# A change to a kernel

A Trainium2 kernel in raw Bass. Each change is traced through the code before it is run; then its result is given, and at the end why.

## The inputs

From the reference program:

~~~python
D_MODEL = 1024
BATCH = 1
SEQ = 256
DEPTH = 2
DEC_BATCH = 8
DEC_SEQ = 4
PAST_LEN = 256
PAGE_SIZE = 128
HEAD_DIM = 64
N_HEADS_A = D_MODEL // HEAD_DIM
MOBA_BLOCK = 256
MOBA_TOPK = 3
MOBA_QCHUNK = 128
DIL_GROUPS = ((128, 1), (512, 4), (2048, 16))
N_GROUPS_B = len(DIL_GROUPS)
N_HEADS_B = D_MODEL // (2 * HEAD_DIM)
W_MAX = max(w for w, _ in DIL_GROUPS)
ROT_DIM = HEAD_DIM // 4
ROPE_THETA = 500000.0
ATTN_SCALE = HEAD_DIM ** -0.5
D_FF = 2816
N_EXPERTS = 8
TOP_K = 2
D_FF_EXPERT = 3584
MOE_BLOCK = 128
N_A_LAYERS = DEPTH // 2
N_B_LAYERS = DEPTH - N_A_LAYERS
N_DENSE = (DEPTH + 1) // 2
N_MOE = DEPTH // 2
RMS_EPS = 1e-6
kernel_name = 'yoco_moba_dilated_moe_step'
~~~

The reference program's inputs, by name, type and shape:

~~~text
x_prompt: float32 [1, 256, 1024]
x_sample: float32 [8, 4, 1024]
cache_a_k: float32 [1, 20, 128, 16, 64]
cache_a_v: float32 [1, 20, 128, 16, 64]
cache_b_k: float32 [8, 256, 8, 64]
cache_b_v: float32 [8, 256, 8, 64]
page_table: int32 [8, 2]
norm_attn_a: float32 [1, 1024]
w_qkv_a: float32 [1, 1024, 3072]
qnorm_a: float32 [1, 64]
knorm_a: float32 [1, 64]
w_o_a: float32 [1, 1024, 1024]
norm_kv_b: float32 [1024]
w_kv_b: float32 [1024, 1024]
knorm_b: float32 [64]
norm_attn_b: float32 [1, 1024]
w_q_b: float32 [1, 1024, 1536]
qnorm_b: float32 [1, 64]
w_o_b: float32 [1, 512, 1024]
norm_ffn: float32 [2, 1024]
w_gu_dense: float32 [1, 1024, 5632]
w_down_dense: float32 [1, 2816, 1024]
w_router: float32 [1, 1024, 8]
w_gu_moe: float32 [1, 8, 1024, 7168]
w_down_moe: float32 [1, 8, 3584, 1024]
~~~

## The kernel

This version passes the check below. Parts that the changes do not touch are left out, as marked.

~~~python
import concourse.bass as bass
from concourse import mybir
from contextlib import ExitStack
F32 = mybir.dt.float32
F32R = mybir.dt.float32r
I32 = mybir.dt.int32
ALU = mybir.AluOpType
ACT = mybir.ActivationFunctionType
AXX = mybir.AxisListType.X
AXXY = mybir.AxisListType.XY
P = 128
D = 1024
# ... lines 13 to 48 left out
for _name, _n in (("ident", P), ("headsum", 32), ("headspread", P), ("featsum", P), ("cos", T), ("sin", T), ("before", P),
# ... lines 50 to 63 left out
def unit_jobs(units):
    jobs, of = [], []
    for kind, i in units:
        of.append(list(range(len(jobs), len(jobs) + (2 if kind == P_ else 1))))
        jobs += [(kind, 2 * i), (kind, 2 * i + 1)] if kind == P_ else [(kind, i)]
    return jobs, of
def build_program(nc, io):
    ctx = ExitStack()
    with ctx:
# ... lines 73 to 75 left out
        def sem(name):
            if name not in named:
                named[name] = ctx.enter_context(nc.semaphore(name))
            return named[name]
# ... lines 80 to 94 left out
        def con(name, rows=P):
            a, b = CONST[name]
            return cst[0:rows, a:b]
# ... lines 98 to 112 left out
        def attention(tag, nh, ng, nmask, off):
            b = dict(tag=tag, nh=nh, ng=ng, nj=nh // 2, nq=ng * nh // 2, w=nh * DH)
            b["units"], b["ps"] = off["units"], off["ps"]
            b["jobs"], b["of"] = unit_jobs(off["units"])
# ... lines 117 to 134 left out
            b["qblk"] = at(f"qblk_{tag}", off["qblk"], [P, ng * 4 * b["qrow"] + 32])
            b["p"] = at(f"p_{tag}", off["p"], [P, b["ps"], ng, 384])
# ... lines 137 to 159 left out
        A["score_banks"], A["pt_banks"], A["pv_banks"], A["s_bank"] = (0, 1, 7, 5), (2,), (3, 4), 6
        B["score_banks"], B["pt_banks"], B["pv_banks"], B["s_bank"] = (0, 1, 2, 5, 7), (3,), (4,), 6
        V_BANKS = (4, 6)
        def score_unit(b, k, g):
            t = next(i for i, js in enumerate(b["of"]) if k in js)
            first, n = b["of"][t][0], len(b["of"][t])
            return b["ng"] * first + n * g + k - first
        def score_bank(b, k, g):
            return b["score_banks"][score_unit(b, k, g) % len(b["score_banks"])]
        def masked_place(b, unit):
            return next(b["ng"] * k + g + 1 for k in range(len(b["jobs"])) for g in range(b["ng"]) if score_unit(b, k, g) == unit)
        def pt_bank(b, k):
            return ps[b["pt_banks"][k % len(b["pt_banks"])]]
        def pv_out(b, j):
            return ps[b["pv_banks"][j % len(b["pv_banks"])]][:, 0:SEQ]
# ... lines 175 to 178 left out
        def job_at(b, k):
            return b["jobs"][k] if 0 <= k < len(b["jobs"]) else ("", 0)
        def exped_count(b, k):
            return sum(2 if kind == P_ else 1 for kind, _ in b["jobs"][:k + 1])
        def scored_count(b, k):
            return b["ng"] * (k + 1)
        def sample_scored(b, z):
            return scored_count(b, b["jobs"].index((S_, z)))
# ... lines 187 to 227 left out
        psum = ctx.enter_context(nc.psum_tensor("psum", [P, 8, 512], F32))
        ps = [psum[:, i, :] for i in range(8)]
# ... lines 230 to 306 left out
        def key_load(eng, b, n, pages=None):
# ... lines 308 to 328 left out
        def query_block(eng, copy, b, gr):
            tg, nj, ng, groups = b["tag"], b["nj"], b["ng"], b["nj"] // 4
# ... lines 331 to 335 left out
            for g in range(ng):
# ... lines 337 to 434 left out
        def _(eng):
# ... lines 436 to 442 left out
            def cosine(b, r):
                eng.wait_ge(sem(f"gained_{b['tag']}"), r + 1)
                nc.gpsimd.tensor_tensor(b["dest"][r], b["gained"][r % 4], con("cos"), ALU.mult).then_inc(sem(f"waved_{b['tag']}"), 1)
            def sine(b, r):
                eng.wait_ge(sem(f"shuffled_{b['tag']}"), r + 1)
                nc.gpsimd.tensor_tensor(sq[:, 5 + r % 3], sq[:, 5 + r % 3], con("sin"), ALU.mult).then_inc(sem(f"waved_{b['tag']}"), 1)
# ... lines 449 to 459 left out
            def store_values(b, out):
                eng.wait_ge(sem(f"vtok_done_{b['tag']}"), b["nj"])
# ... lines 462 to 508 left out
            for i in range(NBLK + 1):
                eng.dma_start(whole(h_rows, i), zeros[:, :, :].rearrange("p r d -> p (r d)")).then_inc(sem("cleared"), 16)
            for i in range(NE, NBLK):
                eng.dma_start(whole(o_rows, i), zeros[:, :, :].rearrange("p r d -> p (r d)")).then_inc(sem("cleared"), 16)
            norm_add("norm_b", KD - 1)
            eng.wait_ge(sem("added_dn"), KD)
            eng.wait_ge(sem("out_stored"), 16)
            eng.wait_ge(sem("cleared"), 16 * (NBLK + 1 + OVER))
            eng.dma_start(B["mask"][:, :], io["mask_b"]).then_inc(sem("mask_loaded_b"), 16)
            for r in range(B["nrot"]):
                cosine(B, r)
                sine(B, r)
                if r == 12:
                    store_keys(B, io["bk"])
            eng.wait_ge(sem("gained_b"), B["nrot"])
            clear_queries(B)
            for n in (3, 4, 0, 1, 2):
                value_load(B, n)
            query_block(eng, nc.gpsimd.tensor_copy, B, 0)
            eng.wait_ge(sem("qblk_b"), 2)
            eng.wait_ge(pieces_split, B["pieces"] + (B["nrot"] + B["nv"]) // 2 + 2)
            new_keys(eng, nc.gpsimd.tensor_copy, B, 0)
            eng.wait_ge(sem("new_keys_b"), 1)
            eng.wait_ge(sem("normed_b"), B["nv"])
            eng.wait_ge(sem("spread_b"), B["nrot"])
            clear_probabilities(B)
            eng.wait_ge(sem("sblk_cleared"), 2)
            eng.wait_ge(pieces_used, PRE - SPL + 1)
            for n in (5, 6):
                value_load(B, n)
            def add_groups(k):
                kind, u = B["jobs"][k]
                p, w, tg = B["p"][:, k % B["ps"]], 384 if kind == P_ else T, "groups_added_b" if kind == P_ else "sample_groups_added_b"
                eng.wait_ge(sem("exped_b"), exped_count(B, k))
                for g in range(1, GB):
                    if g >= 2:
                        eng.wait_ge(sem("group_step"), (GB - 2) * k + g - 1)
                    ins = nc.gpsimd.tensor_tensor(p[:, 0, 0:w], p[:, 0, 0:w], p[:, g, 0:w], ALU.add)
                    ins.then_inc(sem("group_step" if g < GB - 1 else tg), 1)
            z1 = B["jobs"].index((S_, 1))
            z0 = B["jobs"].index((S_, 0))
            for k in range(len(B["jobs"])):
                if k == z0:
                    new_keys(eng, nc.gpsimd.tensor_copy, B, 1)
                    eng.wait_ge(sem("new_keys_b"), 2)
                    query_block(eng, nc.gpsimd.tensor_copy, B, 1)
                    eng.wait_ge(sem("qblk_b"), 3)
                add_groups(k)
                if k == z1 + 1:
                    for n in range(B["vring"], 2 * B["nj"]):
                        value_load(B, n)
            store_values(B, io["bv"])
            for k in range(1, KD):
                if k == 1:
                    eng.wait_ge(sem("norm_squared"), ROW_SQ + 1)
                else:
                    eng.wait_ge(sem("norm_added"), ROW_ADD + k - 1)
                eng.wait_ge(sem("norm_squared"), ROW_SQ + k + 1)
                nc.gpsimd.tensor_tensor(sq[:, 0], sq[:, 0], sq[:, k], ALU.add).then_inc(sem("norm_added"), 1)
            eng.wait_ge(sem("rows_ready"), 6)
            eng.wait_ge(sem("route_ready"), 2)
            for c in range(3):
                w = TB[c][1]
                for i in range(2):
                    nc.gpsimd.indirect_dma_start(h_flat, bass.IndirectOffsetOnAxis(ap=rowi[0:w, i, c:c + 1], axis=0),
                                                 htok[0:w, c, :], None).then_inc(sem("rows_moved"), 16)
            eng.wait_ge(sem("rows_moved"), 96)
            eng.wait_ge(sem("last_stored"), 16)
            for i in range(2):
                for c, (t0, w) in enumerate(TB):
                    nc.gpsimd.indirect_dma_start(mixed[i][0:w, c, :], None, o_flat,
                                                 bass.IndirectOffsetOnAxis(ap=rowi[0:w, 2 + i, c:c + 1], axis=0)).then_inc(sem("rows_moved"), 16)
            for b in "ab":
                eng.wait_ge(sem(f"k_stored_{b}"), 32)
                eng.wait_ge(sem(f"v_stored_{b}"), 32)
        @block.tensor
        def _(eng):
            eng.wait_ge(sem("warm_ready"), 1)
            for i in range(WARM):
                nc.tensor.matmul(ps[1 if i else 6][:, :], warm[:, 0:P], warm[:, :], start=True, stop=True)
# ... lines 589 to 594 stand in the diff
                else:
                    eng.wait_ge(sem("norm_squared"), k - POOL_SQ + 1)
                ins = nc.tensor.matmul(ps[7][:, 0:T], con("featsum"), sq[:, k], start=k == 0, stop=k == KD - 1)
                if k == KD - 1:
                    ins.then_inc(sem("norm_summed"), 1)
            def norm_total(tag, added):
                eng.wait_ge(sem("norm_added"), added)
                nc.tensor.matmul(ps[NORM_BANK[tag]][:, 0:T], con("featsum"), sq[:, 0], start=True, stop=True).then_inc(sem("norm_summed"), 1)
            def first_tile():
                eng.wait_ge(hi_ready, 1)
                for k in range(KD):
                    eng.wait_ge(sem("norm_lo_ready"), norm_count("norm_a", k))
                    nc.tensor.matmul(ps[0][:, 0:T], whi[:, 0, 2 * k * P:2 * k * P + P], hh[:, k], start=k == 0, stop=False)
                    nc.tensor.matmul(ps[0][:, 0:T], whi[:, 0, 2 * k * P:2 * k * P + P], hl[:, k], start=False, stop=False)
                take(0)
                for k in range(KD):
                    ins = nc.tensor.matmul(ps[0][:, 0:T], wlo[:, 0, 2 * k * P:2 * k * P + P], hh[:, k], start=False, stop=k == KD - 1)
                ins.then_inc(tile_sem(tiles_a, 0), 1)
                eng.wait_ge(sem("const_loaded"), 32)
            def project(b, tiles, sources):
                nrot, nt = b["nrot"], b["nrot"] + b["nv"]
                fresh = set()
                for m in range(nt + 2):
                    if m == 0 and b is A:
                        first_tile()
                        fresh.add("norm_a")
                    elif m < nt:
                        if m % 2 == 0:
                            take(b["pieces"] + m // 2)
                        if m >= 4:
                            if m - 4 < nrot:
                                eng.wait_ge(sem(f"gained_{b['tag']}"), m - 3)
                            else:
                                eng.wait_ge(sem(f"normed_{b['tag']}"), m - 3 - nrot)
                        elif b is B:
                            eng.wait_ge(sem("added_dn"), m + 5)
                        name, xh, xl = sources(m)
                        piece = b["pieces"] + m // 2
                        for k in range(KD):
                            if name not in fresh:
                                eng.wait_ge(sem("norm_lo_ready"), norm_count(name, k))
                            c = (k * 2 + m % 2) * P
                            ins = three(ps[m % 4][:, 0:T], whi[:, piece % SPL, c:c + P], wlo[:, piece % SPL, c:c + P],
                                        xh[:, k], xl[:, k], k == 0, k == KD - 1)
                        fresh.add(name)
                        ins.then_inc(tile_sem(tiles, m), 1)
                        if m == 1 and b is B:
                            norm_total("norm_b", 2 * KD - 2)
                    if m % 4 == 0 and 1 <= m // 4 <= nrot // 4:
                        g = m // 4 - 1
                        eng.wait_ge(sem(f"tile_squared_{b['tag']}"), m)
                        if g >= 1:
                            eng.wait_ge(sem(f"head_step_{b['tag']}"), floored_count(g - 1))
                        for c in range(4):
                            ins = nc.tensor.matmul(ps[4][32 * c:32 * c + 32, 0:T], con("headsum"), sq[:, (4 * g + c) % 5], start=True, stop=True)
                        ins.then_inc(sem(f"head_summed_{b['tag']}"), 1)
                    if m % 2 == 1 and 0 <= m - 7 < nrot:
                        r = m - 7
                        eng.wait_ge(sem(f"head_step_{b['tag']}"), factor_count(r // 4))
                        if r >= 2:
                            eng.wait_ge(sem(f"finished_{b['tag']}"), r)
                        for i, bank in enumerate((ps[5], ps[7])):
                            c = 32 * ((r + i) % 4)
                            nc.tensor.matmul(bank[:, 0:T], cst[c:c + 32, slice(*CONST["headspread"])], b["rs"][c:c + 32, 1], start=True, stop=True)\
                                .then_inc(sem(f"spread_{b['tag']}"), 1)
                    if nrot + 2 <= m < nt:
                        turn_values(b, m - nrot - 2)
            def turn_values(b, v):
                tg = b["tag"]
                eng.wait_ge(sem(f"normed_{tg}"), v + 1)
                if v < 2:
                    eng.wait_ge(sem(f"head_step_{tg}"), floored_count(3))
                else:
                    eng.wait_ge(sem(f"vtok_done_{tg}"), v - 1)
                for t0, n in TB:
                    ins = nc.tensor.transpose(ps[V_BANKS[v % 2]][0:n, t0:t0 + P], b["vT"][:, v, t0:t0 + n], con("ident"))
                ins.then_inc(sem(f"vtok_turned_{tg}"), 1)
            def attend(b):
                tg, nj, ng = b["tag"], b["nj"], b["ng"]
                nt = b["nrot"] + b["nv"]
                out_bank = ps[b["s_bank"]]
                def bank_free(k, g):
                    u, ring = score_unit(b, k, g), len(b["score_banks"])
                    if u < ring:
                        bank = b["score_banks"][u]
# ... lines 680 to 683 left out
                    elif ng == 1:
                        eng.wait_ge(sem(f"exped_{tg}"), exped_count(b, u - ring))
                    else:
                        eng.wait_ge(sem(f"masked_{tg}"), masked_place(b, u - ring))
                def pair_scores(ks, j):
                    eng.wait_ge(sem(f"finished_{tg}"), b["nrot"] - nj + j + 1)
                    for g in range(ng):
# ... lines 691 to 699 left out
                def sample_scores(k, z):
                    eng.wait_ge(sem(f"keys_loaded{z}"), b["group_landed"])
                    eng.wait_ge(sem(f"new_keys_{tg}"), z + 1)
                    eng.wait_ge(sem(f"qblk_{tg}"), z // (nj // 4) + 2)
                    for g in range(ng):
                        bank_free(k, g)
                        for s in range(4):
                            for c in range(4):
                                at_ = (4 * g + s) * b["qrow"] + 32 * (4 * z % nj + c)
                                ins = nc.tensor.matmul(ps[score_bank(b, k, g)][32 * c:32 * c + 32, 0:T].rearrange("p (b n) -> p b n", n=32), b["qblk"][:, at_:at_ + 32],
                                                       b["keys"][(4 * z + s) % b["kring"]][:, :, c, :], start=s == 0, stop=s == 3)
                        ins.then_inc(sem(f"scored_{tg}"), 1)
                def turn_probs(k, kind):
                    if ng == 1:
                        eng.wait_ge(sem(f"probs_{tg}"), k + 1)
                    else:
                        kinds = [x for x, _ in b["jobs"][:k + 1]]
                        if kind == S_:
                            eng.wait_ge(sem(f"sample_groups_added_{tg}"), kinds.count(kind))
                        eng.wait_ge(sem(f"sample_probs_{tg}" if kind == S_ else f"probs_{tg}"), kinds.count(kind))
                    if k == 0:
                        eng.wait_ge(sem(f"normed_{tg}"), b["nv"])
                        eng.wait_ge(sem(f"vtok_done_{tg}"), nj)
                    ring = len(b["pt_banks"])
                    if k >= ring:
                        eng.wait_ge(sem(f"pt_copied_{tg}"), k - ring + 1)
                    bank, p = pt_bank(b, k), b["p"][:, k % b["ps"], 0]
                    for c in range(2):
                        nc.tensor.transpose(bank[:, c * P:(c + 1) * P], p[:, c * P:(c + 1) * P], con("ident"))
                    w = P if kind == P_ else NSAMP
                    nc.tensor.transpose(bank[0:w, 2 * P:3 * P], p[:, 2 * P:2 * P + w], con("ident")).then_inc(sem(f"pt_turned_{tg}"), 1)
                def pair_values(ks, j):
                    eng.wait_ge(sem(f"pt_copied_{tg}"), ks[1] + 1)
                    if j == 0:
                        eng.wait_ge(sem(f"normed_{tg}"), b["nv"])
                        eng.wait_ge(sem(f"vtok_done_{tg}"), nj)
                    if j >= len(b["pv_banks"]):
                        eng.wait_ge(sem(f"o_copied_{tg}"), j - len(b["pv_banks"]) + 1)
                        eng.wait_ge(sem(f"o_low_{tg}"), j - len(b["pv_banks"]) + 1)
                    for c, t0, n in ((0, 0, 2 * P), (1, P, P)):
                        for i in range(2):
                            h = 2 * j + i
                            ins = nc.tensor.matmul(pv_out(b, j)[64 * i:64 * i + 64, t0:t0 + n], b["vtok"][:, c, h * DH:(h + 1) * DH],
                                                   b["pt"][:, h % 4, 2 * P * c:2 * P * c + n], start=c == 0, stop=c == 1)
                            if c == 1:
                                ins.then_inc(sem(f"pv_done_{tg}"), 1)
                def sample_values(k, z):
                    j0 = 4 * z % nj
                    eng.wait_ge(sem(f"pt_copied_{tg}"), k + 1)
                    if z >= 1:
                        eng.wait_ge(sem(f"so_copied_{tg}"), z)
                    eng.wait_ge(sem(f"vraw_loaded{z}"), b["group_landed"])
                    for c in range(4):
                        nc.tensor.matmul(out_bank[32 * c:32 * c + 32, 0:P], b["spn"][0:NSAMP, 32 * c:32 * c + 32],
                                         b["vtok"][0:NSAMP, 2, (j0 + c) * P:(j0 + c + 1) * P], start=True, stop=False)
                    for s in range(4):
                        n = 4 * z + s
                        slot = n % b["vring"]
                        for half in range(2):
                            for c in range(4):
                                at_ = 2 * P * s + P * half + 32 * c
                                ins = nc.tensor.matmul(out_bank[32 * c:32 * c + 32, 0:P], b["sblk"][:, at_:at_ + 32],
                                                       b["vraw"][slot][:, half, c * P:(c + 1) * P], start=False, stop=s == 3 and half == 1)
                        ins.then_inc(sem(f"spv_done_{tg}"), 1)
                pick = con("ident").rearrange("p (j s h q) -> p h s j q", j=4, s=4, h=2)
                def pick_rows(z):
                    eng.wait_ge(sem("so_scaled"), b["z0"] + z + 1)
                    for r in range(2):
                        ins = nc.tensor.matmul(out_bank[64 * r:64 * r + 64, 0:64].rearrange("p (s j q) -> p s j q", s=4, j=4),
                                               b["pvs"][:, 64 * r:64 * r + 64], pick[:, r], start=True, stop=True)
                    ins.then_inc(sem("picked"), 1)
                n, lag = len(b["units"]), 1 if ng == 1 else 2
                turn_values(b, nj - 2)
                if ng > 1:
                    turn_values(b, nj - 1)
                for t in range(n + lag + 2):
                    kind, i = unit_at(b, t)
                    if kind == P_:
                        pair_scores(jobs_of(b, t), i)
                    elif kind == S_:
                        sample_scores(jobs_of(b, t)[0], i)
                    if t == 0 and ng == 1:
                        turn_values(b, nj - 1)
# ... lines 783 to 788 stand in the diff
                    if kind2 == P_:
                        pair_values(jobs_of(b, t - lag - 1), i2)
                    elif kind2 == S_:
                        sample_values(jobs_of(b, t - lag - 1)[0], i2)
# ... lines 793 to 798 stand in the diff
                if part == 0:
                    eng.wait_ge(sem("router_scaled"), 1)
                eng.wait_ge(sem("added_wob"), 4 * part + 4)
                for c in range(4):
                    ins = nc.tensor.matmul(ps[6][32 * c:32 * c + 32, 0:T], rwg[:, 4 * part + c], xT[:, 4 * part + c], start=part == 0, stop=part == 1)
                if part == 1:
                    ins.then_inc(sem("routed"), 1)
            def residual(p0, tiles, tag, b, early=False):
                kn, xh, xl, tg = b["nj"], b["ohi"], b["olo"], b["tag"]
                per, groups = tiles[1], kn // 4
                first = 4 * (groups - 1)
                for m in range(2) if early else range(KD):
                    if early:
                        eng.wait_ge(sem(f"exped_{tg}"), exped_count(b, max(k for k in range(len(b["jobs"])) if score_bank(b, k, 0) == m)))
                    if m % per == 0:
                        take(p0 + m // per)
                    if m >= 4:
                        eng.wait_ge(sem(f"added_{tag}"), m - 3)
                    s = (p0 + m // per) % SPL
                    for k in range(first) if early else range(first if m < 2 else 0, kn):
                        if m == 0:
                            eng.wait_ge(sem(f"o_low_{tg}"), k + 1)
                            eng.wait_ge(sem(f"so_copied_{tg}"), groups + k // 4 + 1)
                        c = (k * per + m % per) * P
                        ins = three(ps[m % 4][:, 0:T], whi[:, s, c:c + P], wlo[:, s, c:c + P], xh[:, k], xl[:, k],
                                    k == 0, k == kn - 1)
                    if not early:
                        ins.then_inc(tile_sem(tiles, m), 1)
                    if tag == "wob" and m == 5:
                        router(0)
            for k in range(KD):
                norm_sum("norm_a", k)
            project(A, tiles_a, lambda m: ("norm_a", hh, hl))
            attend(A)
            residual(P_WO, tiles_wo, "wo", A)
            take(P_GU)
            take(P_GU + 1)
            for k in range(KD):
                eng.wait_ge(sem("norm_lo_ready"), norm_count("norm_f", k))
                for t in range(4):
                    slot, c = (P_GU + t // 2) % SPL, (k * 2 + t % 2) * P
                    ins = three(ps[4 + t][:, 0:T], whi[:, slot, c:c + P], wlo[:, slot, c:c + P], hh[:, k], hl[:, k], k == 0, k == KD - 1)
                    if k == KD - 1:
                        ins.then_inc(tile_sem(tiles_gu, t), 1)
            norm_total("norm_f", KD - 1)
            for i in range(1, GU_P // 2):
                for part in range(2):
                    pc = P_GU + 2 * i + part
                    take(pc)
                    if i >= 2 and part == 0:
                        eng.wait_ge(sem("gated"), 2 * (i - 1))
                    if i == 1 and part == 1:
                        eng.wait_ge(sem("norm_root"), NORMS["norm_f"] + 1)
                    for s in range(2):
                        bank = ps[4 * ((i + 1) % 2) + 2 * part + s]
                        for k in range(KD):
                            c = (k * 2 + s) * P
                            ins = three(bank[:, 0:T], whi[:, pc % SPL, c:c + P], wlo[:, pc % SPL, c:c + P], hh[:, k], hl[:, k],
                                        k == 0, k == KD - 1)
                        ins.then_inc(tile_sem(tiles_gu, 4 * i + 2 * part + s), 1)
            for m in range(KD):
                for part in range(2):
                    pc = P_DN + 2 * m + part
                    take(pc)
                    if m < 4 and part == 0:
                        if m == 0:
                            eng.wait_ge(sem("gated"), KF - 2)
                    elif part == 0:
                        eng.wait_ge(sem("added_dn"), m - 3)
                    for k in range(11):
                        kk = 11 * part + k
                        if m == 0:
                            eng.wait_ge(sem("act_lo"), kk + 1)
                        ins = three(ps[m % 4][:, 0:T], whi[:, pc % SPL, k * P:(k + 1) * P], wlo[:, pc % SPL, k * P:(k + 1) * P],
                                    gh[:, kk], gl[:, kk], kk == 0, kk == KF - 1)
                    ins.then_inc(pieces_used, 1)
            project(B, tiles_b, lambda m: ("norm_b2", hh2, hl2) if 4 <= m < 16 else ("norm_b", hh, hl))
            attend(B)
            residual(P_WOB, tiles_wob, "wob", B)
            def turn_rows(src, bank, i):
                half, c = i % 2, i // 2
                t0, w = TB[c]
                for u in range(4):
                    ins = nc.tensor.transpose(ps[bank][0:w, u * P:(u + 1) * P], src[:, 4 * half + u, t0:t0 + w], con("ident"))
                return ins
            def turn_gained(i):
                if i == 0:
                    eng.wait_ge(sem("x_gained"), KD)
                turn_rows(hn, HN_BANK[i], i).then_inc(sem("gained_turned"), 1)
            def turn_raw(i):
                eng.wait_ge(sem("rows_ready"), (2, 3, 4, 5, 6, 6)[i])
                if i == 5:
                    eng.wait_ge(sem("route_ready"), 1)
                turn_rows(xT, X_BANK[i], i).then_inc(sem("x_turned"), 1)
            router(1)
            turn_gained(0)
            turn_gained(1)
            eng.wait_ge(sem("logits_copied"), 1)
            for c, (t0, w) in enumerate(TB):
                ins = nc.tensor.matmul(ps[7][0:w, 8 * c:8 * c + 8], lg[:, t0:t0 + w], con("fold"), start=True, stop=True)
            ins.then_inc(sem("logits_turned"), 1)
            eng.wait_ge(sem("norm_added"), ROW_ADD + KD - 1)
            for c, (t0, w) in enumerate(TB):
                ins = nc.tensor.matmul(ps[5][0:w, c:c + 1], sq[:, 0, t0:t0 + w], con("ones")[:, 0:1], start=True, stop=True)
# ... lines 903 to 908 stand in the diff
                    wd = TB[d][1]
                    tri = con("before" if d == c else "ones", wd)[:, 0:w]
                    ins = nc.tensor.matmul(ps[7][0:w, 32 + 8 * c:40 + 8 * c], tri, sel[0:wd, 0, 8 * d:8 * d + 8], start=d == 0, stop=d == c)
            for d in range(3):
# ... lines 913 to 920 stand in the diff
                for c, (t0, w) in enumerate(TB):
                    if c == 2:
                        eng.wait_ge(sem("y_added"), 2)
                    for r in range(NG):
                        for j in range(4):
                            row = slice(32 * j, 32 * j + 32)
                            ins = nc.tensor.matmul(ps[j + 4 * (c % 2)][0:w, 0:256], pmt4[row, r, t0:t0 + w],
                                                   out_rows[row, r, :], start=r == 0, stop=r == NG - 1)
                    ins.then_inc(sem("scattered"), 1)
            def one_hot_turn(r):
                if r == 0:
                    eng.wait_ge(sem("one_hot"), 2)
                if r == 2:
                    eng.wait_ge(sem("pmt_copied"), 1)
                for c, (t0, w) in enumerate(TB):
                    ins = nc.tensor.transpose(ps[(6, 7, 6)[r]][:, t0:t0 + w], pm4[0:w, c, r, :], con("ident", w)[:, 0:w])
                ins.then_inc(sem("one_hot_turned"), 1)
            def gather():
                eng.wait_ge(sem("one_hot"), 1)
                for c, (t0, w) in enumerate(TB):
                    eng.wait_ge(sem("rows_ready"), 2 * c + 2)
                    for r in range(NG):
                        for j in range(4):
                            ins = nc.tensor.matmul(ps[FIRST_BANKS[r // 2]][32 * j:32 * j + 32, 256 * (r % 2):256 * (r % 2) + 256],
                                                   pm[0:w, c, 32 * r:32 * r + 32], htok[0:w, c, 256 * j:256 * j + 256],
                                                   start=c == 0 and r != 1, stop=c == 2, skip_group_check=r < 2)
                ins.then_inc(sem("rows_gathered"), 1)
            def take_expert(n, q):
                before = PRE // RAW if q % RING < RAW else 0
                eng.wait_ge(exp_loaded[q % RING], 16 * (PER // RING) * n + 16 * (before + q // RING + 1))
            def gate_or_up(n, q):
                half, part, k = q // 16, q // 8 % 2, q % 8
                wd = HALF_W[half]
                take_expert(n, q)
                for r in range(NG):
                    for j in range(4):
                        ins = nc.tensor.matmul(ps[NG * part + r][32 * j:32 * j + 32, 0:wd], xg[:, r, 32 * k:32 * k + 32],
                                               wexp[:, q % RING, wd * j:wd * j + wd], start=k == 0, stop=k == KD - 1)
                ins.then_inc(pieces_used, 1)
            def expert_begin(n):
                eng.wait_ge(sem("xg_ready"), n + 1)
                for q in range(8):
                    gate_or_up(n, q)
            def expert(n, last=False):
                for q in range(8, EXP_GU):
                    if q == 8:
                        eng.wait_ge(sem("x_rows"), 6)
                    if q == 16:
                        eng.wait_ge(sem("silu_done"), 6 * n + NG)
                    if q == 24:
                        eng.wait_ge(sem("gated_up"), 6 * n + NG)
                    gate_or_up(n, q)
                    if last and q == 8:
                        eng.wait_ge(sem("out_copied"), n + 1)
                        one_hot_turn(0)
                        one_hot_turn(1)
                    if last and q == 11:
                        one_hot_turn(2)
                kk = 0
                for dq in range(EXP_DN):
                    q = EXP_GU + dq
                    take_expert(n, q)
                    if dq == 0:
                        eng.wait_ge(sem("act_ready"), 6 * n + NG)
                        eng.wait_ge(sem("out_copied"), n + 1)
                        if last:
                            eng.wait_ge(sem("pmt_copied"), NG)
                    for k in range(DN_CHUNKS[dq]):
                        if kk == 16:
                            eng.wait_ge(sem("act_ready"), 6 * n + 2 * NG)
                        for r in range(NG):
                            for j in range(4):
                                ins = nc.tensor.matmul(ps[6 + r // 2][32 * j:32 * j + 32, 256 * (r % 2):256 * (r % 2) + 256], act[:, r, 32 * kk:32 * kk + 32],
                                                       wexp[:, q % RING, k * D + 256 * j:k * D + 256 * j + 256],
                                                       start=kk == 0 and r != 1, stop=kk == KE - 1, skip_group_check=r < 2)
                        kk += 1
                    ins.then_inc(pieces_used, 1)
            gather()
            for i in range(2, 6):
                turn_raw(i)
# ... lines 1001 to 1017 left out
        def _(eng):
# ... lines 1019 to 1025 left out
            eps = con("eps")
# ... lines 1027 to 1054 left out
            def copy_values(b, v):
# ... lines 1056 to 1061 left out
                nc.scalar.activation(b["vtok"][0:NSAMP, 2, v * P:(v + 1) * P], bank[0:NSAMP, 2 * P:3 * P], ACT.Copy)\
                    .then_inc(sem(f"vtok_done_{tg}"), 1)
            def attend(b):
                tg, nj, ng = b["tag"], b["nj"], b["ng"]
# ... lines 1066 to 1080 left out
                def exp(k, kind, u):
                    if k >= b["ps"] and ng == 1:
                        eng.wait_ge(sem(f"pt_turned_{tg}"), k - b["ps"] + 1)
                    p = b["p"][:, k % b["ps"]]
                    s0 = score_bank(b, k, 0)
                    src = psum[:, s0:s0 + 1, :] if ng == 1 else p
# ... lines 1087 to 1110 left out
                def output_high(j):
                    eng.wait_ge(sem(f"pv_done_{tg}"), 2 * j + 2)
                    nc.scalar.activation(b["ohi"][:, j, 0:SEQ], pv_out(b, j), ACT.Copy).then_inc(sem(f"o_copied_{tg}"), 1)
                def exp_job(k):
                    exp(k, *b["jobs"][k])
                def copy_job(k):
                    copy_probs(k, *b["jobs"][k])
# ... lines 1118 to 1125 left out
                if ng > 1:
                    copy_values(b, nj - 1)
                for t in range(len(b["units"]) + 5):
                    now = jobs_of(b, t)
                    kind4, i4 = unit_at(b, t - 4)
                    if ng == 1:
# ... lines 1132 to 1145 left out
                    else:
                        prompts = [k for k in jobs_of(b, t - 1) if b["jobs"][k][0] == P_]
                        before = jobs_of(b, t - 2)
                        for k in prompts[0:1]:
                            normalise(k, b["jobs"][k][1])
# ... lines 1151 to 1159 left out
                        for k in prompts[1:2]:
                            normalise(k, b["jobs"][k][1])
# ... lines 1162 to 1219 left out
            eng.wait_ge(sem("rows_summed"), 1)
            nc.scalar.activation(mst[:, 0:2, 1], ps[5][:, 0:2], ACT.Sqrt, bias=eps, scale=1.0 / D)
            nc.scalar.activation(mst[0:NSAMP, 2, 1:2], ps[5][0:NSAMP, 2:3], ACT.Sqrt, bias=con("eps", NSAMP), scale=1.0 / D).then_inc(sem("column_ready"), 1)
# ... lines 1223 to 1266 left out
            nc.scalar.activation(mst[:, :, 4], mst[:, :, 3], ACT.Exp).then_inc(sem("column_ready"), 1)
# ... lines 1268 to 1284 left out
        def _(eng):
# ... lines 1286 to 1346 left out
            def attend(b):
                tg, nj, ng = b["tag"], b["nj"], b["ng"]
                groups = nj // 4
                eng.wait_ge(sem(f"mask_loaded_{tg}"), 16)
                def masked_max(k, u):
                    st = b["st"][:, u % 4]
                    if ng > 1 and k >= b["ps"]:
                        eng.wait_ge(sem(f"pt_turned_{tg}"), k - b["ps"] + 1)
                    for g in range(ng):
                        eng.wait_ge(sem(f"scored_{tg}"), score_unit(b, k, g) + 1)
                        for i, (lo, hi) in enumerate(((0, P), (P, 384))):
                            at_ = ps[score_bank(b, k, g)][:, lo:hi]
                            out = at_ if ng == 1 else b["p"][:, k % b["ps"], g, lo:hi]
                            ins = V.tensor_tensor_reduce(out=out, in0=at_, in1=b["mask"][:, 384 * g + lo:384 * g + hi], scale=1.0,
                                                         scalar=-3.0e38, op0=ALU.add, op1=ALU.max, accum_out=st[:, ng * i + g:ng * i + g + 1])
                        ins.then_inc(sem(f"masked_{tg}"), 1)
                    eng.wait_ge(sem(f"masked_{tg}"), scored_count(b, k))
                    V.tensor_reduce(st[:, 8:10], st[:, 0:2 * ng].rearrange("p (a g) -> p a g", g=ng), AXX, ALU.max, negate=True)                        .then_inc(sem(f"maxed_{tg}"), 1)
                def probabilities(k, u):
# ... lines 1366 to 1368 left out
                    if ng > 1:
# ... lines 1370 to 1375 left out
                def sample_max(k, z):
                    st, gr = b["sst"][:, z % 2], z // groups
                    if ng == 1:
                        eng.wait_ge(sem(f"scored_{tg}"), score_unit(b, k, 0) + 1)
                        bank = ps[score_bank(b, k, 0)]
                        V.tensor_tensor(bank[:, PAST:T], bank[:, PAST:T], b["mask"][:, 384 + NSAMP * gr:384 + NSAMP * (gr + 1)], ALU.add)\
                            .then_inc(sem(f"masked_{tg}"), 1)
                        eng.wait_ge(sem(f"masked_{tg}"), scored_count(b, k))
                        V.tensor_reduce(st[:, 4:5], bank[:, 0:T], AXX, ALU.max, negate=True).then_inc(sem(f"smaxed_{tg}"), 1)
                    else:
                        if k >= b["ps"]:
                            eng.wait_ge(sem(f"pt_turned_{tg}"), k - b["ps"] + 1)
                        for g in range(ng):
                            eng.wait_ge(sem(f"scored_{tg}"), score_unit(b, k, g) + 1)
                            at_ = ps[score_bank(b, k, g)][:, 0:T]
                            m0 = 384 * ng + T * (ng * gr + g)
                            V.tensor_tensor_reduce(out=b["p"][:, k % b["ps"], g, 0:T], in0=at_, in1=b["mask"][:, m0:m0 + T], scale=1.0, scalar=-3.0e38,
                                                   op0=ALU.add, op1=ALU.max, accum_out=st[:, g:g + 1]).then_inc(sem(f"masked_{tg}"), 1)
                        eng.wait_ge(sem(f"masked_{tg}"), scored_count(b, k))
                        V.tensor_reduce(st[:, 4:5], st[:, 0:ng], AXX, ALU.max, negate=True).then_inc(sem(f"smaxed_{tg}"), 1)
                def sample_probs(k, z):
                    st = b["sst"][:, z % 2]
                    eng.wait_ge(sem(f"exped_{tg}"), exped_count(b, k))
                    V.reciprocal(st[:, 8:9], st[:, 6:7]).then_inc(sem(f"sample_probs_{tg}" if ng > 1 else f"probs_{tg}"), 1)
# ... lines 1400 to 1406 left out
                def prompt_low(j):
# ... lines 1408 to 1410 left out
                    V.tensor_tensor(b["olo"][:, j, 0:SEQ], pv_out(b, j), b["ohi"][:, j, 0:SEQ].bitcast(F32), ALU.subtract)\
                        .then_inc(sem(f"o_low_{tg}"), 1)
                def max_job(k):
                    kind, u = b["jobs"][k]
                    (masked_max if kind == P_ else sample_max)(k, u)
                def probs_job(k):
                    kind, u = b["jobs"][k]
# ... lines 1418 to 1429 left out
                for t in range(len(b["units"]) + 5):
                    now, before = jobs_of(b, t), jobs_of(b, t - 1)
                    low = unit_at(b, t - (3 if ng == 1 else 4))
                    kind4, i4 = unit_at(b, t - 4)
                    if ng == 1:
# ... lines 1435 to 1536 left out
            iota = con("expert").rearrange("p (c e) -> p c e", e=NE)
# ... lines 1538 to 1547 left out
            eng.wait_ge(sem("column_ready"), 1)
# ... lines 1549 to 1560 left out
            def one_hot(e):
                for c, (t0, w) in enumerate(TB):
                    ins = V.tensor_scalar(pm[0:w, c, :], con("slots", w), pslot[0:w, c, e:e + 1], None, ALU.is_equal)
                ins.then_inc(sem("one_hot"), 1)
            def one_hot_last():
                for c, (t0, w) in enumerate(TB):
                    for r in range(NG):
                        ins = V.tensor_scalar(pm4[0:w, c, r, :].rearrange("p (j s) -> p j s", j=4),
                                              con("slots", w)[:, 32 * r:32 * r + 32].unsqueeze(1).to_broadcast([w, 4, 32]),
# ... lines 1570 to 1605 left out
            V.scalar_tensor_tensor(out=ovf[:, 3, 0:NE], in0=starts, scalar=float(CAP), in1=con("extra"), op0=ALU.mult, op1=ALU.add)
            V.tensor_tensor(s3(10), pslot[:, :, :], con("row0").rearrange("p (c e) -> p c e", e=NE), ALU.add)
# ... lines 1608 to 1629 left out
            eng.wait_ge(sem("column_ready"), 2)
# ... lines 1631 to 1684 left out
def constants():
# ... lines 1686 to 1691 left out
    put("ident", np.eye(P))
# ... lines 1693 to 1743 left out
    return tuple(np.where(m, 0.0, NEG).astype(np.float32) for m in (ma, mb))
# ... lines 1745 to 1793 left out
~~~

## The check

Each version is built for the chip and then run in the instruction-level simulator with its race detector on. The run must end, and the outputs must be finite and agree with the reference within bounds. A version can fail by a data race, a semaphore race, a deadlock, NaN or inf, wrong values, a read of memory that it has not written, or a refusal by the build. The simulator fills memory that was never written with NaN and refuses most reads of bytes that still belong to an earlier tile. The race detector takes semaphore waits and drains, with what follows from them, as order. Queue order serves between TensorE's matmuls and transposes, except in the row-tile case below; on another engine it does not order a compute instruction's write after an earlier compute instruction's read, whatever the distance. It also counts as data races, when nothing orders them, two engines on one PSUM bank and 32-partition quadrant, reads included; two matmuls from different row tiles of one tiling mode into one bank and quadrant; and two Pool instructions in which different Q7 cores both read or both write the same 16 partitions, the cores being counted from each operand's start partition. A wait on an engine's compute instruction covers its earlier compute instructions. Most reads of SBUF or PSUM bytes last written under another tensor's name are refused, padding included.

## Change 1, to the kernel above

~~~diff
--- before.py
+++ after.py
@@ -589,6 +589,9 @@
             eng.wait_ge(sem("sum_loaded"), 16)
             def take(p):
                 eng.wait_ge(pieces_split, p + 1)
+            def idle_products(out, n):
+                for i in range(n):
+                    nc.tensor.matmul(out, con("ident"), con("ident"), start=True, stop=True)
             def norm_sum(tag, k):
                 if k < POOL_SQ:
                     eng.wait_ge(sem("x_squared"), k + 1)
@@ -783,6 +786,12 @@
                     if t == n and ng == 1:
                         residual(P_WO, tiles_wo, "wo", b, True)
                     kind1, i1 = unit_at(b, t - lag)
+                    if ng > 1 and t == 2:
+                        eng.wait_ge(sem(f"vtok_done_{tg}"), nj)
+                        idle_products(pv_out(b, 0)[:, 0:P], 3)
+                    if ng > 1 and t > n:
+                        eng.wait_ge(sem(f"masked_{tg}"), scored_count(b, len(b["jobs"]) - 1))
+                        idle_products(ps[b["score_banks"][0]][:, 0:P], 3)
                     for k in jobs_of(b, t - lag)[0:1]:
                         turn_probs(k, kind1)
                     kind2, i2 = unit_at(b, t - lag - 1)
@@ -793,6 +802,8 @@
                     kind3, i3 = unit_at(b, t - lag - 2)
                     if kind3 == S_:
                         pick_rows(i3)
+                    if ng > 1 and t > n:
+                        idle_products(ps[b["score_banks"][0]][:, 0:P], 3)
                     for k in jobs_of(b, t - lag)[1:2]:
                         turn_probs(k, kind1)
             def router(part):
@@ -903,6 +914,7 @@
             ins.then_inc(sem("rows_summed"), 1)
             for i in range(2, 6):
                 turn_gained(i)
+            idle_products(ps[5][:, 256:384], 1)
             eng.wait_ge(sem("chosen"), 1)
             for c, (t0, w) in enumerate(TB):
                 for d in range(c + 1):
@@ -913,8 +925,10 @@
                 wd = TB[d][1]
                 ins = nc.tensor.matmul(ps[7][:, 56:64], con("ones", wd), sel[0:wd, 0, 8 * d:8 * d + 8], start=d == 0, stop=d == 2)
             ins.then_inc(sem("placed"), 1)
+            idle_products(ps[5][:, 256:384], 3)
             turn_raw(0)
             turn_raw(1)
+            idle_products(ps[5][:, 256:384], 1)
             def scatter():
                 eng.wait_ge(sem("pmt_copied"), NG)
                 eng.wait_ge(sem("last_copied"), 2)
~~~

### Trace

1. The diff, hunk by hunk.
- Hunk 1 defines `idle_products(out, n)`: n matmuls `ident` x `ident` into `out`, start and stop both true, no wait and no increment.
- Hunk 2, in the TensorE `attend(b)`, applies for ng > 1, so B only. At t == 2 it waits `vtok_done_b` >= nj, then puts 3 products in `pv_out(b, 0)[:, 0:P]`, which is bank 4. At t > n it waits `masked_b` >= `scored_count(last job)`, then puts 3 products in bank `score_banks[0]` = 0.
- Hunk 3: at t > n, 3 more products in bank 0 before the second `turn_probs`.
- Hunk 4: one product in `ps[5][:, 256:384]`, after `rows_summed` and `turn_gained(2..5)`, before the wait on `chosen`.
- Hunk 5: three products in the same place after `placed`, one more after `turn_raw(1)`.

2. Legality of the new operand. `con("ident")` is `cst[0:128, a:b]`, 128 columns, in SBUF, and it already feeds the transposes. The output is [128, 128] fp32, 512 bytes, inside one 2 KiB bank. `ps[5][:, 256:384]` covers bytes 1024 to 1536 of bank 5. The operand is ready: `const_loaded` >= 32 is awaited in `first_tile`, long before any call. No form is new for TensorE.

3. Bank 4 at t == 2: who used it before? `turn_values` writes `ps[V_BANKS[v % 2]]`, banks 4 and 6, and ScalarE's `copy_values` evacuates it, its last copy incrementing `vtok_done_b`. With nj value tiles, the wait for nj covers every copy. The head sums in `ps[4]` were read before `head_step_b` reached `floored_count(3)`, which `turn_values` awaits for v < 2. Could an attention product already be there? Values lag by lag + 1 = 3, so `pair_values` for unit 0 runs at t = 3, after t = 2 on this same queue. At t = 2, `unit_at(b, -1)` gives nothing. Bank 4 is free of readers at that point.

4. Is the data in bank 4 spoiled for the later user? `pair_values` opens with `start=c == 0`, so its first matmul of each group clears the written bits over its bank and quadrants and overwrites. The idle values do not survive into columns 0:256. Closed by that start flag.

5. Does the wait at t == 2 block? ScalarE's `copy_values(b, nj - 1)` stands before its unit loop for ng > 1, and TensorE issued `turn_values(b, nj - 1)` before its own loop. Both precede t = 2, so the count can arrive without anything from t = 2 onward.

6. Bank 0 at t > n. For B the reader of score banks is VectorE: `masked_max` and the ng > 1 arm of `sample_max` read `ps[score_bank(...)]` and write `b["p"]`, and exp takes `src = ... else p`. Each group increments `masked_b` once, so job k brings the total to `ng * (k + 1)`. With J jobs the wait is for ng * J, which is every read of every score bank. No score is written after t = n - 1. Bank 0 therefore has neither a pending reader nor a live score.

7. Can that wait deadlock? It stands ahead of `turn_probs` for unit n - 1 at t = n + 1. VectorE's last max waits `pt_turned_b` >= J - ps. TensorE has by then turned everything through unit n - 2 at t = n, which is J minus the 1 or 2 jobs of the last unit. With ps of at least 2 the count is met. The value of `ps` is in a left-out line. Besides its waits for scores, which TensorE has all issued by t = n - 1, VectorE's other waits come from older units: low parts are four units back, while TensorE issues values three trips back. Nothing printed makes a cycle.

8. After the loop, `residual(P_WOB, ...)` writes banks 0 to 3 with `start` at k == 0. Its order against the idle products is TensorE's queue, and the products use the full 128 rows, so no row-tile pairing arises with the residual. The Trainium skill's PSUM page says matmuls complete in program order. Hunk 3 repeats bank 0 under the same already satisfied wait.

9. Hunk 4, bank 5. The TensorE code in order is:
- `eng.wait_ge(sem("norm_added"), ROW_ADD + KD - 1)`
- three matmuls into `ps[5][0:w, c:c + 1]`, then `ins.then_inc(sem("rows_summed"), 1)`
- `turn_gained(i)` for i = 2..5
- `idle_products(ps[5][:, 256:384], 1)`
- `eng.wait_ge(sem("chosen"), 1)`

Who reads bank 5 after `rows_summed`? ScalarE: `eng.wait_ge(sem("rows_summed"), 1)`, then `activation(mst[:, 0:2, 1], ps[5][:, 0:2], ACT.Sqrt, ...)` and `activation(mst[0:NSAMP, 2, 1:2], ps[5][0:NSAMP, 2:3], ...)`, the latter raising `column_ready`. The columns differ (0:3 against 256:384), but the bank is 5 for both, and the product writes all four quadrants while the first Sqrt reads all four.

10. Is there an edge from the Sqrt back to the product? `turn_gained` waits only `if i == 0`, and that call came earlier; for i = 2..5 it goes straight to four transposes each. Those 16 transposes wait for nothing. `column_ready` is awaited on VectorE, and the first TensorE wait that could follow from it is `chosen`, which stands one line after the product. So no edge runs from the Sqrt to the product.

11. Is there an edge the other way, product before Sqrt? ScalarE waits on `rows_summed`, raised by the third row-sum matmul, earlier than the product. A wait covers earlier instructions, not later ones. The two are unordered both ways. The PSUM page of the Trainium skill says that two engines in one bank and quadrant raise `PSUM_COLLISION` even at disjoint columns. Elapsed time over 16 transposes is not an order.

12. Did the earlier code have the same pair? Before the change, nothing printed on TensorE after `rows_summed` names bank 5 ahead of `chosen`. `HN_BANK` is in left-out lines, but the new access names bank 5 outright, whatever that table holds.

13. Hunk 5. These products follow `chosen`. VectorE's `column_ready` >= 1 wait is printed; where `chosen` is raised is not, so whether it covers the Sqrt cannot be read. `X_BANK` readers are also left out. This does not alter step 11.

14. Weighing. The attention products in banks 4 and 0 are closed by `vtok_done_b` and `masked_b`. The single product into bank 5 between `turn_gained(5)` and the `chosen` wait is unordered with ScalarE's Sqrt reads of bank 5 in the same quadrants. It holds on every schedule for a detector that goes by waits. No deadlock or wrong number is in view ahead of it. The forecast is a data race, a PSUM bank conflict.

Verdict before the run: it fails with a data race (chance of passing: 9 in 100).

### Result

The version failed with a data race.

~~~text
PsumBankConflict: PSUM bank conflict (core 0): Activation READ(psum) and the earlier PE WRITE(psum) both use PSUM bank 5, partitions 0-31, and nothing orders them: the earlier instruction is PE instruction #3708 and engine Activation is only synchronized with PE instructions through #3691.
Prior Instruction I-6946 :  PE Matmult out=[dt.float32@psum_set+2816:[[4096, 128], [1, 128]]] in=[dt.float32@cst_set:[[1517, 128], [1, 128]], dt.float32@cst_set:[[1517, 128], [1, 128]]] start_tensor_calc=True stop_tensor_calc=True tile_size=(128, 128) tile_position=(0, 0) 
Current Instruction I-15708 : ACT Activation wait:S[rows_summed]>=1 out=[dt.float32@mst_131_set+1:[[24, 128], [8, 2]]] in=[dt.float32@psum_set+2560:[[4096, 128], [1, 2]], dt.float32@cst_set+1516:[[1517, 128], [1, 1]], 0.0009765625, 0] func=ActivationFunctionType.Sqrt 
~~~

## Trying a fix

Steps 9 to 11 found this fault: PE #3708, the product at `psum+2816`, and Activation's Sqrt at `psum+2560` share bank 5, with Activation synchronized only through PE #3691. TensorE needs a `column_ready` wait before the product; it also covers the later `ps[5]` products, whatever `chosen` covers.

~~~diff
--- before.py
+++ after.py
@@ -915,4 +915,5 @@
             for i in range(2, 6):
                 turn_gained(i)
+            eng.wait_ge(sem("column_ready"), 1)
             idle_products(ps[5][:, 256:384], 1)
             eng.wait_ge(sem("chosen"), 1)
~~~

`column_ready` rises at the second Sqrt, so its first count covers both reads of bank 5. The message shows the first Sqrt needing PE only through #3691, and the second has no printed wait, so a cycle is unlikely. The Exp increment follows the second Sqrt's on the same engine, ScalarE, and both are on compute instructions, which keeps the semaphore sound. The main risk is the left-out `X_BANK`: a raw row turned into bank 5 would clash with the last product. Chance of passing: 85 in 100.

The patched version passed the check.

The patched version passed: one wait on `column_ready` cures the fault and keeps every added product. It gives up any overlap of the product ahead of `chosen` with the two Sqrt reads. The feared clash through the left-out `X_BANK` drew no report, and the `ps[5]` products after `placed` passed behind the same wait, though neither was tested alone; the patched version was not run on a chip.

## Why change 1 failed

The rule is the check's, and the Trainium skill's PSUM page has it too: two engines on one bank and quadrant need an order between them, disjoint columns and reads included. Before the change, `rows_summed` ordered the row sums before the Sqrt, and no printed TensorE line from there to the wait on `chosen` names bank 5 again. The banks of `turn_gained` come from the left-out `HN_BANK`.

A chip has the same hazard: the page reports `PSUM_COLLISION` and mostly wrong data for the reader when the accesses overlap. Whether they would overlap behind sixteen transposes was not run.

The trace in hindsight. Steps 9 to 11 decided it, and they hold. Step 7 left the value of `ps` open; the patched version keeps the attention products and their waits, so in the simulator they neither deadlock nor race. Step 13 left open where `chosen` is raised. The patched version does not answer that, because its wait on `column_ready` stands ahead of those products as well. Step 12 names the left-out `HN_BANK`, but needed no value from it.

To carry over. When filler matmuls are added into a PSUM bank, look for every read or write by another engine in that bank and the quadrants the filler writes, other columns included. Each needs an order with the filler, one way or the other: for example the filler waits for the access or for a later compute instruction of the same engine, or the access waits for the filler or for a later TensorE matmul or transpose. A read's own wait on an earlier producer does not hold a later filler back.
